# A change to a kernel

A Trainium2 kernel in raw Bass. Each change is traced through the code before it is run; then its result is given, and at the end why.

## The inputs

From the reference program:

~~~python
D_MODEL = 1024
BATCH = 1
SEQ = 512
DEPTH = 2
DEC_BATCH = 8
DEC_SEQ = 1
PAST_LEN = 512
PAGE_SIZE = 128
M_HEADS = 4
M_HEAD_DIM = 128
G_HEADS = 4
G_KEY_DIM = 64
G_VAL_DIM = 128
G_GATE_RANK = 16
G_GATE_TAU = 16.0
A_HEADS = 8
A_QK_DIM = 64
A_V_DIM = 128
CHUNK = 64
Q_BLOCK = 128
FFN_HIDDEN = 2816
CONV_WIDTH = 3
NORM_EPS = 1e-6
N_REC_LAYERS = (DEPTH + 1) // 2
N_ATT_LAYERS = DEPTH // 2
M_W = M_HEADS * M_HEAD_DIM
GK_W = G_HEADS * G_KEY_DIM
GV_W = G_HEADS * G_VAL_DIM
REC_IN_SIZES = (M_W, M_W, M_W, M_W, M_HEADS, M_HEADS, GK_W, GK_W, GV_W, GV_W, G_GATE_RANK)
REC_IN_W = sum(REC_IN_SIZES)
REC_OUT_W = M_W + GV_W
A_QK_W = A_HEADS * 2 * A_QK_DIM
A_V_W = A_HEADS * A_V_DIM
ATT_IN_W = 2 * A_QK_W + A_V_W
kernel_name = 'hybrid_mlstm_gla_diffattn_convffn_step'
~~~

The reference program's inputs, by name, type and shape:

~~~text
x_prompt: float32 [1, 512, 1024]
x_sample: float32 [8, 1, 1024]
state_mlstm_C: float32 [1, 8, 4, 128, 128]
state_mlstm_n: float32 [1, 8, 4, 128]
state_mlstm_m: float32 [1, 8, 4]
state_gla_S: float32 [1, 8, 4, 64, 128]
state_ffn_conv: float32 [2, 8, 2, 2816]
cache_k: float32 [1, 40, 128, 8, 128]
cache_v: float32 [1, 40, 128, 8, 128]
page_table: int32 [8, 4]
norm_mix_g: float32 [2, 1024]
norm_ffn_g: float32 [2, 1024]
rec_w_in: float32 [1, 1024, 3608]
rec_b_mgate: float32 [1, 8]
rec_w_gate_up: float32 [1, 16, 256]
rec_b_gate: float32 [1, 256]
rec_m_norm_g: float32 [1, 128]
rec_g_norm_g: float32 [1, 128]
rec_w_out: float32 [1, 1024, 1024]
att_w_in: float32 [1, 1024, 3072]
att_q_norm_g: float32 [1, 64]
att_k_norm_g: float32 [1, 64]
att_lambda_q1: float32 [1, 64]
att_lambda_k1: float32 [1, 64]
att_lambda_q2: float32 [1, 64]
att_lambda_k2: float32 [1, 64]
att_out_norm_g: float32 [1, 128]
att_w_out: float32 [1, 1024, 1024]
ffn_w_up: float32 [2, 1024, 2816]
ffn_w_gate: float32 [2, 1024, 2816]
ffn_conv_w: float32 [2, 3, 2816]
ffn_conv_b: float32 [2, 2816]
ffn_w_down: float32 [2, 2816, 1024]
~~~

## The kernel

This version passes the check below. Parts that the changes do not touch are left out, as marked.

~~~python
import math
from contextlib import ExitStack
import concourse.bass as bass
import numpy as np
from concourse import mybir
P = 128
D_MODEL, T, B = 1024, 512, 8
NT = T + B
HALF = NT // 2
KT = D_MODEL // P
M_HEADS, G_PAIRS, A_HEADS, A_QK = 4, 2, 8, 64
G_KEY = 64
# ... lines 13 to 19 left out
LC_G = 128
# ... lines 21 to 24 left out
LAM_INIT = 0.8 - 0.6 * math.exp(-0.3)
NEG = -1e30
S_REC_IN = 29
S_OUT = 8
S_FFN = 2 * FT
S_DOWN = 16
RAW = 4
# ... lines 32 to 40 stand in the diff
    FIRST[_name] = _n
    _n += _s
N_SLABS = _n
PARAMS = [("g_mix0", KT), ("g_ffn0", KT), ("g_mix1", KT), ("g_ffn1", KT),
          ("conv_w0", 3 * FT), ("conv_b0", FT), ("conv_w1", 3 * FT), ("conv_b1", FT),
          ("b_gate", G_PAIRS), ("g_m", 1), ("g_g", 1), ("g_q", 1), ("g_k", 1), ("g_out", 1),
          ("b_mgate", 1), ("lam_q", 2), ("lam_k", 2), ("m0", B), ("n0", M_HEADS * B),
# ... lines 48 to 53 left out
    at, out = 0, {}
# ... lines 55 to 58 left out
class Steps:
    def __init__(self, sem, names):
        self.sem, self.names = sem, names.split()
        self.n = len(self.names)
    def at(self, name, r=0):
        return r * self.n + self.names.index(name) + 1
    def all(self, r):
        return r * self.n
def build(nc, a):
    F32, F32R, I32 = mybir.dt.float32, mybir.dt.float32r, mybir.dt.int32
    ALU, ACT, AX = mybir.AluOpType, mybir.ActivationFunctionType, mybir.AxisListType
    V, S, G, TE = nc.vector, nc.scalar, nc.gpsimd, nc.tensor
    ds = bass.ds
    ctx = ExitStack()
    with ctx:
        END = 229344
        def place(name, shape, dt=F32, at=None):
            size = 4 * int(np.prod(shape[1:]))
            size += -size % 32
            assert at[0] + size <= END, (name, at[0] + size)
            t = nc.alloc_sbuf_tensor_at(name, shape, dt, offset=at[0])
            at[0] += size
            return t
        def sem(name):
            return ctx.enter_context(nc.semaphore(name))
# ... lines 84 to 88 left out
        one = place("one", [P, 1], at=hold)
# ... lines 90 to 100 left out
        at = [norm_at]
# ... lines 102 to 104 left out
        at = [region]
        z = place("z", [P, 28, NT], at=at)
        gates = place("gates", [P, NT], at=at)
# ... lines 108 to 118 left out
        at = [work]
# ... lines 120 to 126 left out
        at = [work]
# ... lines 128 to 134 left out
        kv = place("kv", [P, B, P], at=at)
# ... lines 136 to 146 left out
        at = [region]
# ... lines 148 to 152 left out
        at = [region + 12 * NT * 4]
# ... lines 154 to 157 left out
        at = [rows_at]
# ... lines 159 to 161 left out
        at = [work]
        log_a = place("log_a", [P, G_PAIRS, NT], at=at)
        a_end = place("a_end", [P, NC_G], at=at)
        a_s = place("a_s", [P, B], at=at)
# ... lines 166 to 172 stand in the diff
        a_hi = place("a_hi", [P, FT, NT], F32R, at=at)
        a_lo = place("a_lo", [P, FT, NT], F32R, at=at)
# ... lines 175 to 180 left out
        at = [region]
# ... lines 182 to 216 left out
        at = [pages_at]
# ... lines 218 to 223 left out
        ps = ctx.enter_context(nc.psum_tensor("ps", [P, 8, 512], F32))
        def p_(name, k=0, n=None):
            lo, hi = columns(PARAMS)[0][name]
            return par[:, lo + k:(hi if n is None else lo + k + n)]
        def c_(name):
            for table, t in ((CONSTS, cst), (CONSTS_REC, crec), (CONSTS_ATT, catt)):
                cols = columns(table)[0]
                if name in cols:
                    return t[:, cols[name][0]:cols[name][1]]
        def half(bank, h):
            return ps[:, bank + h, 0:HALF]
        def pair(bank):
            return ps[:, bank:bank + 2, 0:HALF]
        def two(ap):
            return ap.rearrange("p (a t) -> p a t", a=2)
# ... lines 239 to 241 left out
        slab_done = sem("slab_done")
        drained = sem("drained")
# ... lines 244 to 256 left out
        sP, sA = Steps(sem("sum_pe"), "sum"), Steps(sem("sum_act"), "lr rms")
        nA = Steps(sem("norm_act"), "lr rms hi0 hi1 hi2 hi3 hi4 hi5 hi6 hi7")
        nD = Steps(sem("norm_dve"), "n0 n1 lo0 n2 lo1 n3 lo2 n4 lo3 n5 lo4 n6 lo5 n7 lo6 lo7")
        nP = Steps(sem("norm_pe"), "sum")
        gtD = Steps(sem("gate_dve"), "f i neg lf b m lfm ms ri a nm r20 r21 r22 r23 s0 s1 s2 mo0")
        gtA = Steps(sem("gate_act"), "exp ln acol")
        gtP = Steps(sem("gate_pe"), "acol")
        mP = Steps(sem("mlstm_pe"), "bc0 bc1 bc2 bcs scores vtr ktr num0 st0 num1 st1 num2 st2 num3 st3 dens ssq")
        mA = Steps(sem("mlstm_act"), "ws wi en e kt vt abs abs_s sq lr rms")
        mD = Steps(sem("mlstm_dve"), "em qw ve p cn0 cn1 cn2 cn3 nend den rden h vw kw nw ns nq kv cs cq hs dn rd hs2 t mix")
        hA, hD = Steps(sem("mlstm_out_act"), "hi"), Steps(sem("mlstm_out_dve"), "lo")
        mG = Steps(sem("mlstm_pool"), "cw")
# ... lines 269 to 283 stand in the diff
        oD = Steps(sem("gla_out_dve"), "tp0 t0 mix0 tp1 t1 mix1 lo0 lo1")
        small = Steps(sem("small"), "one eps")
        pads = Steps(sem("pads"), "pad")
        NEXT = "sqq lrq rq kr sqk vr lrk rk vt ssq ssk vtr qn kn"
        def both(engine, names):
            last = " ".join(n for n in names.split() if n not in NEXT.split())
            return Steps(sem("att_" + engine), names), Steps(sem("last_" + engine), last)
        aP, zP = both("pe", "s0 qb s1 ssq t0 v0 s2 t1 v1 s3 t2 v2 t3 v3 st mb ssk sso vtr pv sum")
# ... lines 292 to 296 left out
        bA = Steps(sem("first_act"), "sqs lrs rqs sqq lrq rq kr sqk vr lrk rk vt")
        bD = Steps(sem("first_dve"), "qs qn kn")
        lamP = Steps(sem("lam_pe"), "sum")
        lamA = Steps(sem("lam_act"), "exp")
        lamD = Steps(sem("lam_dve"), "prod sub lam c0 c1 go")
        tP = Steps(sem("soft_pe"), "new turn ssq")
        tA = Steps(sem("soft_act"), "ex sq lr rms hi")
# ... lines 304 to 308 left out
        def wait(eng, steps, name, r=0):
            eng.wait_ge(steps.sem, steps.at(name, r))
# ... lines 311 to 313 left out
        def _(sp):
# ... lines 315 to 321 left out
            def load_phase(name, groups):
                nk = dict((n, k) for n, _, k in PHASES)[name]
                first, end = groups
# ... lines 325 to 392 left out
        def _(pe):
# ... lines 394 to 443 left out
            def slab_part(n, buf, ks, bank, hi=h_hi, lo=h_lo):
                if ks[0] == 0:
                    pe.wait_ge(lo_split, n + 1)
                for k in ks:
                    w = slice(k * P, (k + 1) * P)
                    for g in range(2):
                        for w_part, m_part in ((w_hi, hi), (w_hi, lo), (w_lo, hi)):
                            ins = TE.matmul(half(bank, g), w_part[:, buf, w], m_part[:, k, g * HALF:(g + 1) * HALF],
                                            start=k == 0 and w_part is w_hi and m_part is hi,
                                            stop=k == KT - 1 and w_part is w_lo)
                if KT - 1 in ks:
                    ins.then_inc(slab_done, 1)
# ... lines 456 to 465 left out
            for n in range(len(FIRST_SLABS)):
                multiply("rec_in", h_hi, h_lo, 0, n, 2 * (n % 4), 0, KT, True, True,
                         (lambda k: (nD.sem, nD.at(f"lo{k}"))) if n == 0 else None)
            pe.wait_ge(drained, 4)
# ... lines 470 to 472 left out
            ins.then_inc(gtP.sem, 1)
# ... lines 474 to 480 stand in the diff
                        pe.wait_ge(drained, n)
                    slab_part(n, n % 2, range(k0, k1), 2)
                if h == 0:
                    pe.wait_ge(drained, len(FIRST_SLABS))
                    wait(pe, gtD, "mo0")
                    wait(pe, gtA, "acol")
# ... lines 487 to 492 stand in the diff
                for c in range(NC_M):
# ... lines 494 to 496 left out
                part(0)
                for bank, rows in ((5, v), (4, k)):
                    if bank == 4:
                        wait(pe, mA, "ws", h)
# ... lines 501 to 505 left out
                wait(pe, mA, "en", h)
                for c in range(NC_M):
# ... lines 508 to 516 left out
                    ins.then_inc(mP.sem, 1)
                    TE.matmul(ps[:, c % 2, 0:2 * P], k_tok[:, c, :], v_end[:, c, :, :].rearrange("p a v -> p (a v)"),
# ... lines 519 to 524 stand in the diff
                wait(pe, mA, "sq", h)
                wait(pe, mD, "kv", h)
# ... lines 527 to 542 stand in the diff
                ins.then_inc(oP.sem, 1)
            def near_levels(p, levels, at_bank):
# ... lines 545 to 552 left out
                                key = z[r, 18 + p, t] if lv >= len(LEVELS) else lev[r, lv, t]
                                ins = TE.matmul(ps[o, at_bank + hh, w], key, lev[r, lv, t], start=True, stop=True)
# ... lines 555 to 565 stand in the diff
                    ins = TE.transpose(ps[:, 0, c * P:(c + 1) * P], g_kd[:, c * P:(c + 1) * P], IDENT)
                ins.then_inc(gP.sem, 1)
                if p:
                    wait(pe, gA, "kdt", p)
                    wait(pe, oA, "sq0", p - 1)
# ... lines 571 to 576 stand in the diff
                near_levels(p, (2, 3, 4), 3)
                near_levels(p, (5, 6, 7), 5)
                wait(pe, gA, "kdt", p)
# ... lines 580 to 594 left out
                ins.then_inc(gP.sem, 1)
                if p:
                    wait(pe, oD, "tp1", p - 1)
                for c in range(NC_G):
                    for hh in range(2):
# ... lines 600 to 613 stand in the diff
                if p:
                    wait(pe, oD, "tp0", p - 1)
                for hh, bank in ((0, 7), (1, 2)):
                    for c in range(NC_G):
                        t = slice(c * P, (c + 1) * P)
                        TE.matmul(ps[:, bank, t], g_vt[:, hh, c, :], g_att[:, hh, c, :], start=c == 0, stop=False)
                for c in range(1, NC_G):
                    t = slice(c * P, (c + 1) * P)
                    for hh, bank in ((0, 7), (1, 2)):
                        r = slice(64 * hh, 64 * hh + 64)
                        ins = TE.matmul(ps[:, bank, t], g_s[r, c - 1, :], g_qd[r, t], start=False, stop=c == NC_G - 1)
                ins.then_inc(gP.sem, 1)
                wait(pe, gD, "n0", p)
                wait(pe, gD, "ss", p)
                for hh in range(2):
                    r = slice(64 * hh, 64 * hh + 64)
                    for b in range(B):
                        ins = TE.matmul(ps[:, 5 + hh, 384 + b:385 + b], g_ss[r, b, :], z[r, 16 + p, T + b:T + b + 1],
# ... lines 632 to 638 stand in the diff
            sums_of(3, 0)
            wait(pe, oA, "sq1", G_PAIRS - 1)
            sums_of(5, 1)
            multiply("rec_out", h_hi, h_lo, 0, 0, 0, 6, 2, False, True, out_ready, w_at=6)
            wait(pe, oD, "t1", G_PAIRS - 1)
            wait(pe, oA, "rms1", G_PAIRS - 1)
            project("rec_out", S_OUT, done=1, last_tiles=tile_free)
            pe.wait_ge(drained, FIRST["ffn0"] - 1)
# ... lines 647 to 657 left out
            def v_rows(steps):
# ... lines 659 to 681 left out
            def head(h, u, r_=None, first=False, last=False):
# ... lines 683 to 685 left out
                def part(s, k0, k1):
                    if not last:
                        slab_part(n + s, bufs[s], range(k0, k1), 0, n_hi, n_lo)
# ... lines 689 to 839 left out
        def _(act):
            LN_EXP = "natural_log_exp_and_others"
# ... lines 842 to 845 left out
            def split(name, i, s, nk):
                n = FIRST[name] + s
                act.wait_ge(landed[n % RAW], 16 * (i + n // RAW + 1))
                if is_a_wait(4 * i + (n - 1)):
                    act.wait_ge(slab_done, 4 * i + (n - 1))
                S.copy(w_hi[:, n % 2, 0:nk * P], raw[:, n % RAW, 0:nk * P]).then_inc(hi_split, 1)
# ... lines 852 to 877 left out
            def root(r, bank):
                wait(act, sP, "sum", r - 1)
                rsqrt(two(rstd[:, :]), pair(bank), D_MODEL, sA, "lr", r - 1).then_inc(sA.sem, 1)
            def norm(bank):
                wait(act, nP, "sum")
                wait(act, small, "eps")
                rsqrt(two(rstd[:, :]), pair(bank), D_MODEL, nA, "lr").then_inc(nA.sem, 1)
# ... lines 885 to 892 left out
                        S.copy(n_hi[:, c, :], hn[:, c % 2, :]).then_inc(n_high, 1)
            def rec_step(n):
                act.wait_ge(slab_done, n + 1)
                out = gates[:, :] if REC_TILES[n] == 28 else z[:, REC_TILES[n], :]
                bank = 2 * (n % 4) if n < len(FIRST_SLABS) else 2
                S.copy(two(out), pair(bank)).then_inc(drained, 1)
                if n + 2 < S_REC_IN:
                    split("rec_in", 0, n + 2, KT)
                else:
                    split("rec_out", 0, n + 2 - S_REC_IN, KT)
            def nothing(i, s):
                pass
            def ffn(layer):
# ... lines 906 to 922 left out
                walk(act, name, split, drain)
# ... lines 924 to 932 left out
            rec_step(1)
            wait(act, gtD, "neg")
            S.activation(f_log[:, :], f_neg[:, :], ACT.Exp).then_inc(gtA.sem, 1)
            wait(act, gtA, "exp")
            S.activation(f_log[:, :], f_log[:, :], ACT.Ln, bias=one[0:4, :]).then_inc(gtA.sem, 1)
            for n in range(2, len(FIRST_SLABS)):
                rec_step(n)
# ... lines 940 to 946 stand in the diff
                if h:
                    wait(act, mD, "mix", h - 1)
                S.activation(e_negm[:, :], ps[:, 6, :], ACT.Exp).then_inc(mA.sem, 1)
                wait(act, mD, "em", h)
                for c in range(NC_M):
                    ins = S.activation(e_mat[:, c, :], e_mat[:, c, :], ACT.Exp, bias=a_col[:, c, h:h + 1])
                ins.then_inc(mA.sem, 1)
                rec_step(first)
                wait(act, mP, "ktr", h)
                S.copy(k_tok[:, :, :].rearrange("p c k -> p (c k)"), ps[:, 4, :]).then_inc(mA.sem, 1)
                S.copy(v_tok[:, :, :].rearrange("p c k -> p (c k)"), ps[:, 5, :]).then_inc(mA.sem, 1)
                act.wait_ge(drained, first + 1)
# ... lines 959 to 968 stand in the diff
                rec_step(first + 2)
                rec_step(first + 3)
                wait(act, mP, "dens", h)
# ... lines 972 to 997 stand in the diff
                    wait(act, gP, "oi", p - 1)
                S.activation(g_qd[:, :], bc[:, :], ACT.Exp).then_inc(dA.sem, 1)
                S.activation(a_end[:, :], bc[:, LC_G - 1::LC_G], ACT.Exp).then_inc(dA.sem, 1)
            def chunks(p):
                wait(act, gP, "vt", p)
# ... lines 1003 to 1008 stand in the diff
                wait(act, gP, "far", p)
                wait(act, zG, "att")
                far = ps[:, 0:2, :].rearrange("p h (c t) -> p h c t", t=LC_G)
                for r, t in ((slice(0, 64), slice(64, 128)), (slice(0, 32), slice(32, 64)), (slice(64, 96), slice(96, 128))):
                    ins = S.copy(g_att[r, :, :, t], far[r, :, :, t])
                ins.then_inc(gA.sem, 1)
                S.activation(a_s[:, :], log_a[:, p, T:NT], ACT.Exp).then_inc(gA.sem, 1)
                wait(act, gD, "n0", p)
# ... lines 1017 to 1020 left out
                ins.then_inc(gA.sem, 1)
            def squares(p):
                wait(act, gP, "oi", p)
                for hh, bank in ((0, 7), (1, 2)):
                    S.activation(sq[:, hh, 0:T], ps[:, bank, :], ACT.Square)
                wait(act, gP, "os", p)
                S.copy(g_os[:, :, :], ps[:, 5:7, 384:384 + B]).then_inc(gA.sem, 1)
                for hh in range(2):
                    S.activation(sq[:, hh, T:NT], ps[:, 5 + hh, 384:384 + B], ACT.Square).then_inc(oA.sem, 1)
            def outputs(p, banks):
                for hh in range(2):
                    wait(act, oP, f"ssq{hh}", p)
                    rsqrt(two(sq[:, hh, :]), pair(banks[hh]), P, oA, f"lr{hh}", p).then_inc(oA.sem, 1)
# ... lines 1034 to 1040 stand in the diff
            wait(act, mD, "mix", M_HEADS - 1)
            S.copy(h_hi[:, 0:4, :], z[:, 12:16, :]).then_inc(hA.sem, 1)
# ... lines 1043 to 1058 left out
            wait(act, lamP, "sum")
# ... lines 1060 to 1081 left out
            def head(h, u, i, h0, last=False):
                sP_, sA_, sD_, r = (zP, zA, zD, 0) if last else (aP, aA, aD, h)
                def exps(k):
                    wait(act, sD_, f"nx{k}", r)
                    for c in range(2):
                        ins = S.activation(e_att[:, k % 2, c, 0:(k + 1) * P], ps[:, 2 + c, 0:(k + 1) * P], ACT.Exp,
                                           bias=mx[:, k % 2, c:c + 1], scale=A_QK ** -0.5, accum_out=sm[:, k % 2, c:c + 1])
# ... lines 1089 to 1171 left out
        def _(dve):
            def split(name, i, s, nk):
                n = FIRST[name] + s
                dve.wait_ge(hi_split, 4 * i + (n + 1))
                V.tensor_tensor(w_lo[:, n % 2, 0:nk * P], raw[:, n % RAW, 0:nk * P],
                                w_hi[:, n % 2, 0:nk * P].bitcast(F32), ALU.subtract).then_inc(lo_split, 1)
# ... lines 1178 to 1306 left out
            V.tensor_tensor(a_row[:, :], i_pre[:, 0:T], b_row[:, :], ALU.subtract).then_inc(gtD.sem, 1)
# ... lines 1308 to 1311 left out
            for c in range(1, NC_M):
                t = slice(c * P, (c + 1) * P)
                V.tensor_scalar(r_inter[:, t], r_intra[:, t], m_run[:, c * P - 1:c * P], None, ALU.add).then_inc(gtD.sem, 1)
            V.tensor_tensor(r_s[:, 0:B], r_s[:, 0:B], m_out[:, 1:1 + B], ALU.subtract).then_inc(gtD.sem, 1)
            V.tensor_scalar(r_s[:, B:2 * B], m_out[:, 1:1 + B], -1.0, None, ALU.mult).then_inc(gtD.sem, 1)
            V.tensor_tensor(r_s[:, 2 * B:3 * B], i_pre[:, T:NT], m_out[:, 1:1 + B], ALU.subtract).then_inc(gtD.sem, 1)
            V.tensor_copy(m_out[:, 0:1], m_run[:, T - 1:T]).then_inc(gtD.sem, 1)
            split("rec_in", 0, 5, KT)
            split("rec_in", 0, 6, KT)
            K_SCALE = float(P) ** -0.5
            def rows(ap, n):
                return ap.unsqueeze(2).to_broadcast([P, ap.shape[1], n])
            def cols_(ap, n):
                return ap.unsqueeze(1).to_broadcast([P, n, ap.shape[1]])
# ... lines 1326 to 1332 stand in the diff
                        split("rec_out", 0, n - S_REC_IN, KT)
                wait(dve, mP, "bc0", h)
                V.tensor_tensor(e_mat[:, :, :], ps[:, 0, :].rearrange("p (c t) -> p c t", c=NC_M),
                                cols_(c_("causal_T"), NC_M), ALU.add).then_inc(mD.sem, 1)
                wait(dve, mA, "wi", h)
                V.tensor_tensor(q_w[:, :], q[:, 0:T], w_int[:, :], ALU.mult).then_inc(mD.sem, 1)
                wait(dve, mA, "vt", h)
# ... lines 1340 to 1347 left out
                V.scalar_tensor_tensor(out=flat, in0=ps[:, 7, :], scalar=K_SCALE, in1=flat, op0=ALU.mult,
# ... lines 1349 to 1354 stand in the diff
                        if h:
                            dve.wait_ge(c_out, 16 * h)
                        V.tensor_copy(c_n[:, :], ps[:, 0, 0:2 * P]).then_inc(mD.sem, 1)
                    else:
                        wait(dve, mD, f"cn{c - 1}", h)
                        V.scalar_tensor_tensor(out=c_n[:, :], in0=c_n[:, :], scalar=w_int[:, (c + 1) * P - 1:(c + 1) * P],
                                               in1=ps[:, c % 2, 0:2 * P], op0=ALU.mult, op1=ALU.add).then_inc(mD.sem, 1)
                wait(dve, mD, "cn3", h)
                V.tensor_copy(n_end[:, h:h + 1], c_n[:, P:P + 1]).then_inc(mD.sem, 1)
                wait(dve, mA, "abs", h)
# ... lines 1365 to 1374 left out
                V.tensor_tensor(nw[:, :], p_("n0", h * B, B), w_s[:, 0, :], ALU.mult).then_inc(mD.sem, 1)
                wait(dve, mD, "nw", h)
                V.tensor_tensor(n_s[:, h, :], nw[:, :], k_ws[:, :], ALU.add).then_inc(mD.sem, 1)
# ... lines 1378 to 1380 left out
                V.tensor_tensor(kv[:, :, :], row_k, rows(v_ws[:, :], P), ALU.mult).then_inc(mD.sem, 1)
                wait(dve, mG, "cw", h)
                wait(dve, mD, "kv", h)
                V.tensor_tensor(c_s[:, :, :], c_s[:, :, :], kv[:, :, :], ALU.add).then_inc(mD.sem, 1)
# ... lines 1385 to 1387 left out
                V.tensor_tensor(kv[:, :, :], c_s[:, :, :], row_q, ALU.mult).then_inc(mD.sem, 1)
                wait(dve, mD, "cq", h)
                V.tensor_reduce(hnum_s[:, :], kv[:, :, :], AX.X, ALU.add).then_inc(mD.sem, 1)
                wait(dve, mA, "abs_s", h)
                V.tensor_tensor(den_s[:, :], den_s[:, :], w_s[:, 1, :], ALU.max).then_inc(mD.sem, 1)
                wait(dve, mD, "dn", h)
# ... lines 1394 to 1428 stand in the diff
                for l, m in enumerate(LEVELS):
                    early, late = halves_of(bc[:, :], m)
                    to_early, to_late = halves_of(lev[:, l, :], m)
                    edge = early[:, :, m - 1:m].to_broadcast([P, T // (2 * m), m])
                    V.tensor_tensor(to_late, late, edge, ALU.subtract)
                    ins = V.tensor_tensor(to_early, edge, early, ALU.subtract)
# ... lines 1435 to 1437 left out
                V.tensor_tensor(g_kd[:, :].rearrange("p (c t) -> p c t", c=NC_G),
                                bc_c[:, :, LC_G - 1:LC_G].to_broadcast([P, NC_G, LC_G]), bc_c, ALU.subtract).then_inc(dD.sem, 1)
            def factors(p):
                q, k = z[:, 16 + p, 0:T], z[:, 18 + p, 0:T]
                wait(dve, dA, "one", p)
# ... lines 1443 to 1455 left out
            def near(p):
# ... lines 1457 to 1460 left out
                for n in range(len(NEAR) + 2):
                    if n % 3 == 0:
                        wait(dve, gP, "nearA" if n == 0 else "nearB", p)
                    part = ps[:, 3 + n // 3 * 2:5 + n // 3 * 2, (n % 3) * LC_G:(n % 3 + 1) * LC_G]
                    src = part.rearrange("p h (c t) -> p h c t", t=BLK)
                    mark = marks[:, n:n + 1, :].to_broadcast([P, 2 * NC_G, BLK])
                    if n == 0:
                        V.tensor_tensor(g_near[:, :, :, :], src, mark.rearrange("p (h c) t -> p h c t", h=2),
                                        ALU.mult).then_inc(gD.sem, 1)
                    else:
                        wait(dve, gD, ("n16", "n8", "n4", "n2", "n1")[n - 1], p)
                        V.copy_predicated(g_near[:, :, :, :], mark.bitcast(I32).rearrange("p (h c) t -> p h c t", h=2),
                                          src).then_inc(gD.sem, 1)
            def states(p):
                wait(dve, gP, "st", p)
                if p:
                    dve.wait_ge(gs_out, 16)
                    wait(dve, gP, "oi", p - 1)
                for c in range(NC_G):
                    if c == 0:
                        V.tensor_copy(g_s[:, 0, :], ps[:, 2, 0:P]).then_inc(gD.sem, 1)
                    else:
                        wait(dve, gD, f"s{c - 1}", p)
                        V.scalar_tensor_tensor(out=g_s[:, c, :], in0=g_s[:, c - 1, :], scalar=a_end[:, c:c + 1],
# ... lines 1485 to 1493 stand in the diff
            def outputs(p):
                for hh, bank in ((0, 7), (1, 2)):
                    wait(dve, oA, f"rms{hh}", p)
                    V.tensor_tensor(g_h[:, hh, 0:T], ps[:, bank, :], sq[:, hh, 0:T], ALU.mult).then_inc(oD.sem, 1)
                    V.tensor_tensor(g_h[:, hh, T:NT], g_os[:, hh, :], sq[:, hh, T:NT], ALU.mult).then_inc(oD.sem, 1)
                    wait(dve, oD, f"t{hh}", p)
                    V.scalar_tensor_tensor(out=hn[:, hh, :], in0=g_h[:, hh, :], scalar=p_("g_g"), in1=z[:, 24 + 2 * p + hh, :],
                                           op0=ALU.mult, op1=ALU.mult).then_inc(oD.sem, 1)
                for hh in range(2):
                    wait(dve, oA, f"hi{hh}", p)
                    c = 4 + 2 * p + hh
# ... lines 1505 to 1513 stand in the diff
            sample_states(0)
# ... lines 1515 to 1520 left out
            walk(dve, "rec_out", split, out_drain("rec_out", 1, "g_ffn0", True))
            ffn(0)
            walk(dve, "down0", split, down_drain("down0", 2, "g_mix1"))
            walk(dve, "att_q", split, q_drain)
            V.tensor_tensor(lam[0:64, 0:2], p_("lam_q")[0:64, :], p_("lam_k")[0:64, :], ALU.mult).then_inc(lamD.sem, 1)
            wait(dve, lamA, "exp")
            V.tensor_tensor(lam[:, 0:1], lam[:, 2:3], lam[:, 3:4], ALU.subtract).then_inc(lamD.sem, 1)
            wait(dve, lamD, "sub")
            V.tensor_scalar(lam[:, 0:1], lam[:, 0:1], LAM_INIT, None, ALU.add).then_inc(lamD.sem, 1)
# ... lines 1530 to 1687 left out
        def _(pool):
            def times_rows(out, a_, row, n):
                return G.tensor_tensor(out, a_, row.unsqueeze(2).to_broadcast([P, B, n]), ALU.mult)
            def spread(out, row, n=B):
                return G.tensor_tensor(out, IDENT.unsqueeze(1).to_broadcast([P, n, P]),
                                       row.unsqueeze(2).to_broadcast([P, n, P]), ALU.mult)
# ... lines 1694 to 1702 left out
            def sample_rows(h):
                for n in range(2):
                    pool.wait_ge(drained, REC_TILES.index(4 * n + h) + 1)
                    pool.dma_start(a["rows"][h, n].rearrange("b k -> k b"), z[:, 4 * n + h, T:NT],
                                   allow_slow_non_contiguous=True).then_inc(rows_out, 16)
            sample_rows(0)
            for h in range(M_HEADS):
# ... lines 1710 to 1716 left out
                pool.dma_start(row_k, a["rows"][h, 1].unsqueeze(0).to_broadcast([P, B, P])).then_inc(kb_in, 16)
                wait(pool, mA, "ws", h)
# ... lines 1719 to 1721 left out
                pool.dma_start(row_q, a["rows"][h, 0].unsqueeze(0).to_broadcast([P, B, P])).then_inc(qb_in, 16)
                if h < M_HEADS - 1:
                    sample_rows(h + 1)
                wait(pool, mD, "nend", h)
                pool.dma_start(a["o_c"][:, h], c_n[:, 0:P]).then_inc(c_out, 16)
                wait(pool, mD, "cs", h)
# ... lines 1728 to 1735 stand in the diff
                if p:
# ... lines 1737 to 1745 stand in the diff
                wait(pool, gA, "as", p)
                pool.wait_ge(g_s_in, 16 * (p + 1))
                times_rows(g_ss[:, :, :], g_ss[:, :, :], a_s[:, :], P).then_inc(gG.sem, 1)
                wait(pool, gD, "s3", p)
                pool.dma_start(a["o_s"][:, p], g_s[:, NC_G - 1, :]).then_inc(gs_out, 16)
                wait(pool, gD, "ss", p)
                pool.dma_start(a["o_ss"][:, p], g_ss[:, :, :]).then_inc(gss_out, 16)
            pool.wait_ge(gs_out, 16 * G_PAIRS)
            pool.wait_ge(gss_out, 16 * G_PAIRS)
# ... lines 1755 to 1823 left out
    before = (i[:, None] <= i[None, :])
# ... lines 1825 to 1841 left out
def kernel(**inputs):
# ... lines 1843 to 1846 left out
    def column(values, rows=P, at=0):
# ... lines 1848 to 1862 left out
           "b_gate": feature_tiles(v["rec_b_gate"][0]), "g_m": v["rec_m_norm_g"][0][:, None],
# ... lines 1864 to 1872 left out
    def ffn_slabs(layer):
        up, gate = slabs(v["ffn_w_up"][layer]), slabs(v["ffn_w_gate"][layer])
# ... lines 1875 to 1889 left out
    outs = {"o_y": (P, KT, NT), "o_m": (4, 1 + B), "o_c": (P, M_HEADS, P), "o_cs": (P, M_HEADS, B, P),
            "o_n": (P, M_HEADS), "o_ns": (P, M_HEADS, B), "o_s": (P, G_PAIRS, P), "o_ss": (P, G_PAIRS, B, P),
            "o_k": (P, A_HEADS, NT), "o_v": (P, A_HEADS, NT), "o_conv": (2, P, FT, 2 + B), "o_conv_s1": (2, P, FT, B)}
    nc = bacc.Bacc("TRN2", target_bir_lowering=False, num_devices=1)
    aps = {}
    arrays = {n: np.ascontiguousarray(t) for n, t in arrays.items()}
    for n, t in arrays.items():
        aps[n] = nc.dram_tensor(f"in_{n}", t.shape, mybir.dt.from_np(t.dtype), kind="ExternalInput").ap()
# ... lines 1898 to 1903 stand in the diff
    o = {n: np.asarray(r[f"out_{n}"]) for n in outs}
# ... lines 1905 to 1918 left out
~~~

## The check

Each version is built for the chip and then run in the instruction-level simulator with its race detector on. The run must end, and the outputs must be finite and agree with the reference within bounds. A version can fail by a data race, a semaphore race, a deadlock, NaN or inf, wrong values, a read of memory that it has not written, or a refusal by the build. The simulator fills memory that was never written with NaN and refuses most reads of bytes that still belong to an earlier tile.

## Change 1, to the kernel above

~~~diff
--- before.py
+++ after.py
@@ -32,9 +32,12 @@
 PHASES = [("rec_in", S_REC_IN, KT), ("rec_out", S_OUT, KT), ("ffn0", S_FFN, KT), ("down0", S_DOWN, KD),
           ("att_q", A_HEADS, KT), ("att_kv", 2 * A_HEADS, KT), ("att_out", S_OUT, KT), ("ffn1", S_FFN, KT), ("down1", S_DOWN, KD)]
 FIRST_SLABS = [28, 0, 4, 8, 12]
-HEAD_SLABS = [[13, 1, 5, 9, 24, 25], [14, 2, 6, 10, 26, 27], [15, 3, 7, 11, 16, 17], [18, 19, 20, 21, 22, 23]]
-REC_TILES = FIRST_SLABS + sum(HEAD_SLABS, [])
-PER_HEAD = len(HEAD_SLABS[0])
+HEAD_SLABS = [[13, 1, 5, 9, 24, 25], [14, 2, 6, 10, 26], [15, 3, 7, 11, 27], [16, 18, 20, 21, 23]]
+GLA_SLABS = [17, 19, 22]
+REC_TILES = FIRST_SLABS + sum(HEAD_SLABS, []) + GLA_SLABS
+HEAD_FIRST = [len(FIRST_SLABS) + sum(len(s) for s in HEAD_SLABS[:h]) for h in range(M_HEADS)]
+GLA_FIRST = S_REC_IN - len(GLA_SLABS)
+DECAY_HEADS = (1, 2)
 FIRST = {}
 _n = 0
 for _name, _s, _k in PHASES:
@@ -166,7 +169,7 @@
         g_h = place("g_h", [P, 2, NT], at=at)
         g_ss = place("g_ss", [P, B, P], at=at)
         g_kv = place("g_kv", [P, B, P], at=at)
-        g_dv = place("g_dv", [P, 2, B, P], at=at)
+        g_vb = place("g_vb", [P, G_PAIRS, B, P], at=at)
         assert at[0] <= norm_at, (at[0], norm_at)
         ln_t = g_h
         at = [region]
@@ -269,15 +272,17 @@
         rows_out, kb_in, qb_in = sem("rows_out"), sem("kb_in"), sem("qb_in")
         lP = Steps(sem("decay_pe"), "up")
         lA = Steps(sem("decay_act"), "exp ln")
-        lD = Steps(sem("decay_dve"), "z neg lf la q8")
+        lD = Steps(sem("decay_dve"), "z neg lf")
+        qD = Steps(sem("decay_end"), "q0 la q1")
         fA = Steps(sem("ffn_act"), "tail gelu hi")
         fD = Steps(sem("ffn_dve"), "u t0 t1 s1 t2 s0 scaled prod lo")
         dA = Steps(sem("gla_decay_act"), "one same far near kend qe aend")
         dD = Steps(sem("gla_decay_dve"), "bc far near kend one qk_far qk_near kd qd")
-        gP = Steps(sem("gla_pe"), "vt kdt nearA nearB far st vb oi os")
+        gP = Steps(sem("gla_pe"), "vt kdt nearA nearB far st oi os")
         gA = Steps(sem("gla_act"), "vt kdt far as diag osc")
         gD = Steps(sem("gla_dve"), "n16 n8 n4 n2 n1 n0 s0 s1 s2 s3 kv ss")
-        gG = Steps(sem("gla_pool"), "dv sa")
+        gG = Steps(sem("gla_pool"), "sa")
+        v_rows_out, v_rows_in = sem("v_rows_out"), [sem(f"v_rows_in{p}") for p in range(G_PAIRS)]
         zG = Steps(sem("gla_zero"), "att")
         oP = Steps(sem("gla_out_pe"), "ssq0 ssq1")
         oA = Steps(sem("gla_out_act"), "sq0 sq1 lr0 rms0 lr1 rms1 hi0 hi1")
@@ -474,7 +479,7 @@
             SEL = c_("sel_head").rearrange("p (h m) -> p h m", h=M_HEADS)
             for h in range(M_HEADS):
                 q, k, v = z[:, h, :], z[:, 4 + h, :], z[:, 8 + h, :]
-                first = len(FIRST_SLABS) + PER_HEAD * h
+                first = HEAD_FIRST[h]
                 def part(j, k0=0, k1=KT):
                     n = first + j
                     if k0 == 0:
@@ -487,6 +492,8 @@
                 else:
                     wait(pe, mD, "cq", h - 1)
                     wait(pe, mA, "rms", h - 1)
+                if h - 1 in DECAY_HEADS:
+                    wait(pe, lD, "z", DECAY_HEADS.index(h - 1))
                 for bank, row in ((0, r_intra), (1, r_inter), (6, r_negm)):
                     TE.matmul(ps[:, bank, :], SEL[0:4, h, :], row[:, :], start=True, stop=True).then_inc(mP.sem, 1)
                 TE.matmul(ps[:, 4, 0:3 * B], SEL[0:4, h, :], r_s[:, :], start=True, stop=True).then_inc(mP.sem, 1)
@@ -519,6 +526,13 @@
                               start=True, stop=True).then_inc(mP.sem, 1)
                     part(2, 2 * c, 2 * c + 2)
                 part(3)
+                if h in DECAY_HEADS:
+                    p = DECAY_HEADS.index(h)
+                    wait(pe, mD, "cn3", h)
+                    for n in range(2):
+                        ins = TE.matmul(half(0, n), c_("w_gate_up")[64:80, p * P:(p + 1) * P],
+                                        gates[64:80, n * HALF:(n + 1) * HALF], start=True, stop=True)
+                    ins.then_inc(lP.sem, 1)
                 wait(pe, mD, "nq", h)
                 TE.matmul(ps[:, 6, 0:B], ONES, nq[:, :], start=True, stop=True).then_inc(mP.sem, 1)
                 part(4)
@@ -527,16 +541,12 @@
                 for n in range(2):
                     ins = TE.matmul(half(4, n), ONES, sq[:, 0, n * HALF:(n + 1) * HALF], start=True, stop=True)
                 ins.then_inc(mP.sem, 1)
-                if h < M_HEADS - 1:
+                if len(HEAD_SLABS[h]) > 5:
                     part(5)
-            for p in range(G_PAIRS):
-                for n in range(2):
-                    ins = TE.matmul(half(6 * p, n), c_("w_gate_up")[64:80, p * P:(p + 1) * P],
-                                    gates[64:80, n * HALF:(n + 1) * HALF], start=True, stop=True)
-            ins.then_inc(lP.sem, 1)
-            part(PER_HEAD - 1)
-            pe.wait_ge(drained, S_REC_IN)
-            wait(pe, lD, "z")
+            pe.wait_ge(drained, GLA_FIRST)
+            slab_part(GLA_FIRST, GLA_FIRST % 2, range(KT), 2)
+            wait(pe, mA, "rms", M_HEADS - 1)
+            slab_part(GLA_FIRST + 1, (GLA_FIRST + 1) % 2, range(KT), 4)
             def sums_of(bank, hh):
                 for n in range(2):
                     ins = TE.matmul(half(bank, n), ONES, sq[:, hh, n * HALF:(n + 1) * HALF], start=True, stop=True)
@@ -555,11 +565,17 @@
                 ins.then_inc(gP.sem, 1)
             for p in range(G_PAIRS):
                 if p:
-                    wait(pe, gD, "kv", p - 1)
+                    wait(pe, gA, "far", p - 1)
+                    pe.wait_ge(drained, S_REC_IN)
+                else:
+                    wait(pe, mD, "cn3", M_HEADS - 1)
                 for hh in range(2):
                     for c in range(NC_G):
                         ins = TE.transpose(ps[:, hh, c * P:(c + 1) * P], z[:, 20 + 2 * p + hh, c * P:(c + 1) * P], IDENT)
                 ins.then_inc(gP.sem, 1)
+                if p == 0:
+                    pe.wait_ge(drained, GLA_FIRST + 1)
+                    slab_part(GLA_FIRST + 2, (GLA_FIRST + 2) % 2, range(KT), 2)
                 wait(pe, dD, "kd", p)
                 wait(pe, gA, "vt", p)
                 for c in range(NC_G):
@@ -571,6 +587,8 @@
                     sums_of(0, 0)
                 wait(pe, dD, "qk_near", p)
                 wait(pe, dA, "same", p)
+                if p == 0:
+                    pe.wait_ge(drained, S_REC_IN)
                 if p:
                     wait(pe, gD, "n0", p - 1)
                     wait(pe, gA, "osc", p - 1)
@@ -600,14 +618,6 @@
                         r = slice(64 * hh, 64 * hh + 64)
                         ins = TE.matmul(ps[r, 2, c * P:(c + 1) * P], g_kdt[:, c, r], g_vt[:, hh, c, :], start=True, stop=True)
                 ins.then_inc(gP.sem, 1)
-                wait(pe, gG, "dv", p)
-                wait(pe, gA, "far", p)
-                for n in range(2):
-                    for hh, half_ones in ((0, c_("ones_lo")), (1, c_("ones_hi"))):
-                        ins = TE.matmul(ps[:, n, :], half_ones,
-                                        g_dv[:, hh, 4 * n:4 * n + 4, :].rearrange("p b v -> p (b v)"),
-                                        start=hh == 0, stop=hh == 1)
-                ins.then_inc(gP.sem, 1)
                 wait(pe, gA, "diag", p)
                 wait(pe, dD, "qd", p)
                 wait(pe, gD, "s3", p)
@@ -632,7 +642,7 @@
                                         start=True, stop=True)
                 ins.then_inc(gP.sem, 1)
             wait(pe, hD, "lo")
-            wait(pe, gD, "kv", G_PAIRS - 1)
+            wait(pe, gA, "far", G_PAIRS - 1)
             out_ready = lambda k: (hD.sem, hD.at("lo")) if k < 4 else (oD.sem, oD.at(f"lo{k % 2}", (k - 4) // 2))
             multiply("rec_out", h_hi, h_lo, 0, 0, 0, 0, 6, True, False, out_ready, signal=False)
             wait(pe, oA, "sq0", G_PAIRS - 1)
@@ -940,7 +950,7 @@
             wait(act, gtP, "acol")
             S.copy(a_col[:, :, :], ps[:, 7, 0:4 * NC_M].rearrange("p (c h) -> p c h", h=4)).then_inc(gtA.sem, 1)
             for h in range(M_HEADS):
-                first = len(FIRST_SLABS) + PER_HEAD * h
+                first = HEAD_FIRST[h]
                 wait(act, mP, "bcs", h)
                 S.activation(w_s[:, :, :].rearrange("p a b -> p (a b)"), ps[:, 4, 0:3 * B], ACT.Exp).then_inc(mA.sem, 1)
                 S.activation(w_int[:, :], ps[:, 1, :], ACT.Exp).then_inc(mA.sem, 1)
@@ -959,10 +969,9 @@
                 gate = (z[:, 12:14, :], z[:, 14, :], z[:, 15, :], None)[h]
                 if gate is not None:
                     S.activation(gate, gate, ACT.Sigmoid)
-                if h == 2:
+                else:
                     S.activation(z[:, 24:28, :], z[:, 24:28, :], ACT.Silu)
-                if gate is not None:
-                    S.preload_act_table_set(LN_EXP)
+                S.preload_act_table_set(LN_EXP)
                 rec_step(first + 1)
                 wait(act, mP, "num3", h)
                 S.activation(den[:, :], ps[:, 7, :], ACT.Abs).then_inc(mA.sem, 1)
@@ -972,26 +981,32 @@
                 S.activation(den_s[:, :], ps[:, 6, 0:B], ACT.Abs).then_inc(mA.sem, 1)
                 wait(act, mD, "hs2", h)
                 S.activation(sq[:, 0, :], h_head[:, :], ACT.Square).then_inc(mA.sem, 1)
+                if h in DECAY_HEADS:
+                    p = DECAY_HEADS.index(h)
+                    wait(act, lD, "neg", p)
+                    S.activation(z[:, 22, :], z[:, 22, :], ACT.Exp).then_inc(lA.sem, 1)
+                    wait(act, lA, "exp", p)
+                    S.activation(z[:, 22, :], z[:, 22, :], ACT.Ln, bias=one[:, :]).then_inc(lA.sem, 1)
                 rec_step(first + 4)
                 wait(act, mP, "ssq", h)
                 rsqrt(two(rstd[:, :]), pair(4), P, mA, "lr", h).then_inc(mA.sem, 1)
-                if h < M_HEADS - 1:
+                if len(HEAD_SLABS[h]) > 5:
                     rec_step(first + 5)
-            wait(act, lD, "neg")
-            S.activation(ln_t[:, :, :], ln_t[:, :, :], ACT.Exp).then_inc(lA.sem, 1)
-            wait(act, lA, "exp")
-            S.activation(ln_t[:, :, :], ln_t[:, :, :], ACT.Ln, bias=one[:, :]).then_inc(lA.sem, 1)
             def decays(p):
                 if p:
                     wait(act, gP, "far", p - 1)
                 else:
-                    wait(act, lD, "q8")
+                    wait(act, qD, "la")
                 S.activation(lev[:, len(LEVELS), :], log_a[:, p, 0:T], ACT.Exp).then_inc(dA.sem, 1)
+                if p:
+                    wait(act, qD, "q1")
                 S.copy(lev[:, len(LEVELS) + 1, :], z[:, 16 + p, 0:T]).then_inc(dA.sem, 1)
                 flat = lev[:, :, :].rearrange("p l t -> p (l t)")
                 for name, lo, hi in (("far", 0, 2), ("near", 2, len(LEVELS))):
                     wait(act, dD, name, p)
                     S.activation(flat[:, lo * T:hi * T], flat[:, lo * T:hi * T], ACT.Exp).then_inc(dA.sem, 1)
+                    if p == 0 and name == "far":
+                        rec_step(GLA_FIRST + 1)
                 wait(act, dD, "kend", p)
                 S.activation(g_kd[:, :], g_kd[:, :], ACT.Exp).then_inc(dA.sem, 1)
                 if p:
@@ -1003,6 +1018,8 @@
                 if p:
                     wait(act, gP, "oi", p - 1)
                 S.copy(g_vt[:, :, :, :].rearrange("p h c v -> p h (c v)"), ps[:, 0:2, :]).then_inc(gA.sem, 1)
+                if p == 0:
+                    rec_step(GLA_FIRST + 2)
                 wait(act, gP, "kdt", p)
                 S.copy(g_kdt[:, :, :].rearrange("p c v -> p (c v)"), ps[:, 0, :]).then_inc(gA.sem, 1)
             def scores(p):
@@ -1034,7 +1051,8 @@
                 for hh in range(2):
                     wait(act, oD, f"mix{hh}", p)
                     S.copy(h_hi[:, 4 + 2 * p + hh, :], hn[:, hh, :]).then_inc(oA.sem, 1)
-            rec_step(S_REC_IN - 1)
+            wait(act, qD, "la")
+            rec_step(GLA_FIRST)
             decays(0)
             chunks(0)
             act.wait_ge(slab_done, S_REC_IN)
@@ -1326,7 +1344,7 @@
             for h in range(M_HEADS):
                 q, k, v, gate = z[:, h, :], z[:, 4 + h, :], z[:, 8 + h, :], z[:, 12 + h, :]
                 def rec_split(j):
-                    n = len(FIRST_SLABS) + PER_HEAD * h + j + 2
+                    n = HEAD_FIRST[h] + j + 2
                     if n < S_REC_IN:
                         split("rec_in", 0, n, KT)
                     else:
@@ -1349,6 +1367,11 @@
                                        op1=ALU.mult).then_inc(mD.sem, 1)
                 rec_split(0)
                 rec_split(1)
+                if h - 1 in DECAY_HEADS:
+                    p = DECAY_HEADS.index(h - 1)
+                    wait(dve, lA, "ln", p)
+                    V.scalar_tensor_tensor(out=z[:, 17 + 2 * p, :], in0=z[:, 17 + 2 * p, :], scalar=0.0, in1=z[:, 22, :],
+                                           op0=ALU.min, op1=ALU.subtract).then_inc(lD.sem, 1)
                 for c in range(NC_M):
                     wait(dve, mP, f"st{c}", h)
                     if c == 0:
@@ -1394,35 +1417,37 @@
                 V.reciprocal(den_s[:, :], den_s[:, :]).then_inc(mD.sem, 1)
                 wait(dve, mD, "rd", h)
                 V.tensor_tensor(h_head[:, T:NT], hnum_s[:, :], den_s[:, :], ALU.mult).then_inc(mD.sem, 1)
+                if h in DECAY_HEADS:
+                    p = DECAY_HEADS.index(h)
+                    log_p = z[:, 17 + 2 * p, :]
+                    wait(dve, lP, "up", p)
+                    V.tensor_scalar(two(log_p), pair(0), p_("b_gate", p, 1), None, ALU.add).then_inc(lD.sem, 1)
+                    wait(dve, lD, "z", p)
+                    V.scalar_tensor_tensor(out=z[:, 22, :], in0=log_p, scalar=-1.0, in1=log_p, op0=ALU.mult,
+                                           op1=ALU.min).then_inc(lD.sem, 1)
+                elif h == M_HEADS - 1:
+                    dve.wait_ge(drained, REC_TILES.index(16) + 1)
+                    V.tensor_scalar(z[:, 16, :], z[:, 16, :], float(G_KEY) ** -0.5, None, ALU.mult).then_inc(qD.sem, 1)
                 rec_split(4)
                 wait(dve, mA, "rms", h)
                 V.tensor_tensor(hn[:, 0, :], h_head[:, :], rstd[:, :], ALU.mult).then_inc(mD.sem, 1)
                 wait(dve, mD, "t", h)
                 V.scalar_tensor_tensor(out=gate, in0=hn[:, 0, :], scalar=p_("g_m"), in1=gate, op0=ALU.mult,
                                        op1=ALU.mult).then_inc(mD.sem, 1)
-                if h < M_HEADS - 1:
+                if len(HEAD_SLABS[h]) > 5:
                     rec_split(5)
-            wait(dve, lP, "up")
             dve.wait_ge(c_out, 16 * M_HEADS)
             dve.wait_ge(cs_out, 16 * M_HEADS)
-            for p in range(G_PAIRS):
-                ins = V.tensor_scalar(two(log_a[:, p, :]), pair(6 * p), p_("b_gate", p, 1), None, ALU.add)
-            ins.then_inc(lD.sem, 1)
-            wait(dve, lD, "z")
-            V.scalar_tensor_tensor(out=ln_t[:, :, :], in0=log_a[:, :, :], scalar=-1.0, in1=log_a[:, :, :], op0=ALU.mult,
-                                   op1=ALU.min).then_inc(lD.sem, 1)
-            wait(dve, lA, "ln")
-            V.scalar_tensor_tensor(out=log_a[:, :, :], in0=log_a[:, :, :], scalar=0.0, in1=ln_t[:, :, :], op0=ALU.min,
-                                   op1=ALU.subtract).then_inc(lD.sem, 1)
-            wait(dve, lD, "lf")
-            V.tensor_scalar(log_a[:, :, :], log_a[:, :, :], 1.0 / 16.0, None, ALU.mult).then_inc(lD.sem, 1)
-            V.tensor_scalar(z[:, 16:18, :], z[:, 16:18, :], float(G_KEY) ** -0.5, None, ALU.mult).then_inc(lD.sem, 1)
-            wait(dve, lD, "q8")
+            wait(dve, lD, "lf", G_PAIRS - 1)
+            V.tensor_scalar(log_a[:, :, :], z[:, 17:20:2, :], 1.0 / 16.0, None, ALU.mult).then_inc(qD.sem, 1)
+            wait(dve, qD, "la")
             def halves_of(ap, m):
                 v = ap.rearrange("p (n a m) -> p n a m", a=2, m=m)
                 return v[:, :, 0, :], v[:, :, 1, :]
             def decays(p):
                 V.tensor_tensor_scan(bc[:, :], c_("reset_m"), log_a[:, p, 0:T], 0.0, ALU.mult, ALU.add).then_inc(dD.sem, 1)
+                if p == 0:
+                    split("rec_in", 0, GLA_FIRST + 2, KT)
                 wait(dve, dD, "bc", p)
                 if p:
                     wait(dve, gP, "far", p - 1)
@@ -1485,9 +1510,8 @@
                                                in1=ps[:, 2, c * P:(c + 1) * P], op0=ALU.mult, op1=ALU.add).then_inc(gD.sem, 1)
             def sample_states(p):
                 k = z[:, 18 + p, :]
-                wait(dve, gP, "vb", p)
-                V.tensor_tensor(g_kv[:, :, :], ps[:, 0:2, :].rearrange("p n (b k) -> p (n b) k", k=P), rows(k[:, T:NT], P),
-                                ALU.mult).then_inc(gD.sem, 1)
+                dve.wait_ge(v_rows_in[p], 32)
+                V.tensor_tensor(g_kv[:, :, :], g_vb[:, p, :, :], rows(k[:, T:NT], P), ALU.mult).then_inc(gD.sem, 1)
                 wait(dve, gG, "sa", p)
                 wait(dve, gD, "kv", p)
                 V.tensor_tensor(g_ss[:, :, :], g_ss[:, :, :], g_kv[:, :, :], ALU.add).then_inc(gD.sem, 1)
@@ -1505,9 +1529,12 @@
                     V.tensor_tensor(h_lo[:, c, :], hn[:, hh, :], h_hi[:, c, :].bitcast(F32), ALU.subtract).then_inc(oD.sem, 1)
             decays(0)
             factors(0)
-            rec_split(PER_HEAD - 1)
+            split("rec_out", 0, 0, KT)
+            dve.wait_ge(drained, REC_TILES.index(17) + 1)
+            V.tensor_scalar(z[:, 17, :], z[:, 17, :], float(G_KEY) ** -0.5, None, ALU.mult).then_inc(qD.sem, 1)
             wait(dve, hA, "hi")
             V.tensor_tensor(h_lo[:, 0:4, :], z[:, 12:16, :], h_hi[:, 0:4, :].bitcast(F32), ALU.subtract).then_inc(hD.sem, 1)
+            split("rec_out", 0, 1, KT)
             near(0)
             states(0)
             decays(1)
@@ -1728,8 +1755,14 @@
                 pool.dma_start(a["o_cs"][:, h], c_s[:, :, :]).then_inc(cs_out, 16)
             pool.dma_start(a["o_n"], n_end[:, :]).then_inc(outs, 16)
             pool.dma_start(a["o_ns"], n_s[:, :, :]).then_inc(outs, 16)
+            def value_rows(tile):
+                pool.wait_ge(drained, REC_TILES.index(tile) + 1)
+                pool.dma_start(a["v_rows"][tile - 20].rearrange("b k -> k b"), z[:, tile, T:NT],
+                               allow_slow_non_contiguous=True).then_inc(v_rows_out, 16)
+            value_rows(20)
+            value_rows(21)
+            value_rows(23)
             pool.wait_ge(mD.sem, mD.all(M_HEADS))
-            pool.wait_ge(drained, S_REC_IN - 2)
             pool.wait_ge(c_out, 16 * M_HEADS)
             pool.wait_ge(cs_out, 16 * M_HEADS)
             for p in range(G_PAIRS):
@@ -1737,9 +1770,12 @@
                     wait(pool, gP, "os", p - 1)
                     pool.wait_ge(gss_out, 16)
                 pool.dma_start(g_ss[:, :, :], a["state_s"][:, p]).then_inc(g_s_in, 16)
+                if p == 0:
+                    value_rows(22)
+                pool.wait_ge(v_rows_out, 64)
                 for hh in range(2):
-                    ins = spread(g_dv[:, hh, :, :], z[:, 20 + 2 * p + hh, T:NT])
-                ins.then_inc(gG.sem, 1)
+                    pool.dma_start(g_vb[64 * hh:64 * hh + 64, p, :, :],
+                                   a["v_rows"][2 * p + hh].unsqueeze(0).to_broadcast([64, B, P])).then_inc(v_rows_in[p], 16)
                 if p == 0:
                     wait(pool, hD, "lo")
                     G.memset(g_att[:, :, :, :], 0.0).then_inc(zG.sem, 1)
@@ -1898,6 +1934,7 @@
     for n, shape in outs.items():
         aps[n] = nc.dram_tensor(f"out_{n}", shape, mybir.dt.float32, kind="ExternalOutput").ap()
     aps["rows"] = nc.dram_tensor("rows", (M_HEADS, 2, B, P), mybir.dt.float32, kind="Internal").ap()
+    aps["v_rows"] = nc.dram_tensor("v_rows", (2 * G_PAIRS, B, P), mybir.dt.float32, kind="Internal").ap()
     aps["past"] = nc.dram_tensor("past", (B, P, 2 * P), mybir.dt.float32, kind="Internal").ap()
     build(nc, aps)
     r = run_bass_kernel_spmd(nc, [{f"in_{n}": t for n, t in arrays.items()}], core_ids=[0]).results[0]
~~~

### Trace

1. Hunks in order.
   - Slab order: HEAD_SLABS lengths become 6, 5, 5, 4+1=5, then GLA_SLABS [17, 19, 22]; HEAD_FIRST, GLA_FIRST and DECAY_HEADS are new.
   - g_dv [P,2,B,P] becomes g_vb, the same bytes.
   - Semaphores: lD is shortened, qD is new, gP loses "vb", gG loses "dv", and v_rows_out and v_rows_in are new.
   - PE: the gate matmuls move into heads 1 and 2, banks 0-1. Slab 26 goes to bank 2, slab 27 to bank 4, slab 28 to bank 2. The waits around vt, nearA and rec_out are altered, and the vb matmuls are removed.
   - ACT: Silu moves to head 3. The Exp and Ln work on z[:,22]. rec_step(26), (27) and (28) are relocated.
   - : the decay steps z, neg and lf move into the heads, with q0; la and q1 come after the heads. Splits 28, 29 and 30 are explicit, and g_kv reads g_vb.
   - Pool: value rows travel through the DRAM tensor v_rows.

2. Numbering. The first 5 slabs are 28, 0, 4, 8, 12. Head 0 holds slabs 5-10, head 1 holds 11-15, head 2 holds 16-20, head 3 holds 21-25. GLA tiles 17, 19, 22 are slabs 26, 27, 28. HEAD_FIRST is [5, 11, 16, 21] and GLA_FIRST = 29-3 = 26. All 29 tiles appear once.

3. Is every slab split in order on DVE? `n = HEAD_FIRST[h] + j + 2` gives 7-12, 13-17, 18-22, 23-27. Then comes `split("rec_in", 0, GLA_FIRST + 2, KT)` = 28, then rec_out 0 and 1. On ACT, rec_step(n) splits n+2: rec_step(26) gives 28, rec_step(27) gives rec_out 0, rec_step(28) gives rec_out 1. The two sequences match.

4. Decay in heads 1 and 2. PE waits `mD, "cn3"`, so DVE has read banks 0 and 1, and then writes half(0, n). DVE waits lP, writes z17 (p=0) or z19 (p=1), waits "z", and writes z22. ACT waits "neg", then runs Exp and Ln with waits. DVE waits "ln" in the next head and writes lf. Order of lD: z0=1, neg0=2, lf0=3, z1=4, neg1=5, lf1=6, matching the code. PE's next bc0 write into bank 0 waits lD "z" for that p. The scratch z22 is reused only after DVE's own lf0, which the wait for lD "z" of p=1, ahead of neg1, covers. Reuse of banks 0-1 is ordered.

5. Do z17, z19 and z22 get overwritten too early? DVE waits lf1 and writes log_a from z[:,17:20:2], with qD "la" = 2. ACT has `wait(act, qD, "la")` before rec_step(26), and 27 and 28 follow. All three slab drains come after the reads.

6. log_a lies in the work area with mLSTM buffers. Before it, DVE waits c_out and cs_out at 64, and mA "rms" of head 3, which itself follows mP "ssq". ACT and PE are past their mLSTM reads there. Closed for the printed users.

7. Silu at head 3 reads z24:28. Tile 27 is slab 20, and ACT waits drained first+1 = 22, so it is present. Sigmoid tiles 13, 14 and 15 are slabs 5, 11 and 16, against waits of 6, 12 and 17. Good.

8. Slab 26 on PE: `pe.wait_ge(drained, GLA_FIRST)` = 26, so slab 25 has left banks 2-3. It writes banks 2 and 3, and slab_done becomes 27. ACT rec_step(26) waits 27 and copies to z17; drained becomes 27.

9. Slab 27: `slab_part(GLA_FIRST + 1, (GLA_FIRST + 1) % 2, range(KT), 4)` writes half(4, g), i.e. banks 4 and 5, after mA "rms" has emptied pair(4). slab_done becomes 28. Which bank does its drain read? rec_step is printed whole and no hunk changes it: `bank = 2 * (n % 4) if n < len(FIRST_SLABS) else 2`. For n=27, 27 < 5 is false, so bank = 2. `S.copy(two(out), pair(bank))` reads banks 2 and 3, not 4 and 5. Nothing printed drains slab 27 from bank 4. Tile 19, the second pair's key, would receive slab 26's or slab 28's data.

10. Slab 28 against that copy. PE, after the p=0 vt transposes, has `pe.wait_ge(drained, GLA_FIRST + 1)` = 27 and then `slab_part(GLA_FIRST + 2, ..., 2)`, writing banks 2 and 3. Drained 27 means slabs 0..26 are copied, not slab 27. The other wait is lo_split 29, from DVE's split 28, which needs hi_split 29 from ACT rec_step(26). Neither implies rec_step(27). In the other direction, rec_step(27) waits slab_done 28, which is slab 27, plus dD "far" and the Exp before it. DVE issues split 28 before computing "far". So PE's write of slab 28 into banks 2-3 and ACT's read of banks 2-3 have no order either way. With the drain at bank 4 the 27 wait would suffice; as written the accesses overlap. The Trainium skill's PSUM page says the chip neither arbitrates nor stalls two engines on one bank and quadrant; it reports a collision.

11. Could a hidden line order them? Between PE's vt increment and slab_part(28) the diff shows adjacent lines, and in ACT's decays(0) the route to rec_step(27) is printed too. The left-out middle of DVE decays produces far without waiting on slab_done 29 in any printed line. No order is seen.

12. Is there a deadlock before this? Slab 28 needs split 28, which needs rec_step(26), which needs slab 26: a chain with no cycle. ACT's split of 28 needs slab_done 27, already met. rec_step(28) follows vt and needs slab_done 29, which depends only on splits already made. qD "q1" comes after `drained` 27. No cycle.

13. Value rows: tiles 20, 21 and 23 are drained before their DMAs. Tile 22 waits drained 29. v_rows_out 64 means all four landed before any read. Each v_rows_in[p] collects 2×16 = 32. g_vb is written after mD.all, c_out and cs_out. Each p has its own slice. DMA from a DRAM broadcast into 64 partitions is plain. Closed.

14. Forecast. The mismatch in step 9 makes tile 19 wrong on every schedule, but that shows only at the final comparison. Step 10 is met earlier, in the middle of the run: an unordered PE write and ACT read on PSUM banks 2-3, which the race detector should report. The data race ranks first, with wrong values as the alternative.

Verdict before the run: it fails with a data race (chance of passing: 3 in 100).

### Result

The version failed with a data race.

~~~text
PsumBankConflict: PSUM bank conflict (core 0): Activation READ(ps) and the earlier PE WRITE(ps) both use PSUM bank 2, partitions 0-31, and nothing orders them: the earlier instruction is PE instruction #1521 and engine Activation is only synchronized with PE instructions through #1504.
Prior Instruction I-2752 :  PE Matmult out=[dt.float32@ps_set+1024:[[4096, 128], [1, 260]]] in=[dt.float32r@h_hi_59_set+520:[[4160, 128], [1, 260]], dt.float32r@w_lo_57_set+128:[[2816, 128], [1, 128]]] start_tensor_calc=False stop_tensor_calc=False tile_size=(128, 128) tile_position=(0, 0) 
Current Instruction I-7319 : ACT TensorCopy wait:S[slab_done]>=28 out=[dt.float32@z_65_set+9880:[[14560, 128], [1, 520]]] in=[dt.float32@ps_set+1024:[[4096, 128], [512, 2], [1, 260]]]  update:S[drained]++1
~~~

## Trying a fix

Steps 9 and 10 found this fault. Activation's wait `slab_done` >= 28 marks `rec_step(27)`, reading bank 2. PE #1521, with w_lo+128 and h_hi+520, is slab 28's k=1 matmul, beyond #1504. The drain must instead read slab 27's own banks, 4 and 5.

~~~diff
--- before.py
+++ after.py
@@ -905,5 +905,5 @@
                 act.wait_ge(slab_done, n + 1)
                 out = gates[:, :] if REC_TILES[n] == 28 else z[:, REC_TILES[n], :]
-                bank = 2 * (n % 4) if n < len(FIRST_SLABS) else 2
+                bank = 2 * (n % 4) if n < len(FIRST_SLABS) else 4 if n == GLA_FIRST + 1 else 2
                 S.copy(two(out), pair(bank)).then_inc(drained, 1)
                 if n + 2 < S_REC_IN:
~~~

Only slab 27's drain moves, to the banks its matmuls wrote, so tile 19 gets its own data. Slab 28's wait on `drained` 27 then covers the last earlier reader of banks 2-3. The near levels wait for `drained` 29 before reusing banks 4 and 5. No count or space changes. The remaining risk is a second fault in the moved decay steps, value rows or left-out lines, hidden because the run stopped early. Chance of passing: 80 in 100.

The patched version passed the check.

The pass confirms that reading banks 4-5 for slab 27 cures the fault, and that no second fault remained for this check to find. It does not prove any single hunk of the change alone, and the patched version was not run on a chip. The patch adds no wait, keeps the whole change and gives up no overlap. PE and `rec_step` still state the bank separately. The other end could be mended instead: slab 27's matmuls would go to bank 2 behind `drained` 27, and slab 28's would then have to wait for `drained` 28. That form was not run.

## Why change 1 failed

The rule is that two engines which use one PSUM bank and quadrant must be ordered, even when each works on a different slab. It comes from the message and from the Trainium skill's PSUM page.

Before the change, `slab_part(n, n % 2, range(k0, k1), 2)` and the drain used the same banks, behind `pe.wait_ge(drained, n)`.

A chip is harmed too: the page gives collisions and wrong reads, and even without overlap tile 19 gets the wrong banks' data (not run).

The trace in hindsight. Steps 9 and 10 decided it: the bank mismatch, then the missing order between slab 28's write and slab 27's drain.

Step 12 has a false clause: slab_done 29 "depends only on splits already made". It also needs `pe.wait_ge(drained, GLA_FIRST + 1)`, drained 27. The no-cycle conclusion stands, since ACT's own `rec_step(26)` supplies it.

Step 11 left open whether a hidden line of DVE `decays` orders the two; the message settles that none does. The wrong data in tile 19 (steps 9 and 14) never reached a comparison. The patched version does not have it, because its drain reads banks 4-5. The pass also supports steps 4 to 8 and 13 in the simulator.

To carry over. When a change sends one slab's matmuls to a different PSUM bank, evaluate the drain's bank expression for that slab number, and check which slabs the next writer's `drained` count covers.
